# A change to a kernel

A Trainium2 kernel in raw Bass. Each change is traced through the code before it is run; then its result is given, and at the end why.

## The inputs

From the reference program:

~~~python
D_MODEL = 2048
BATCH = 1
SEQ = 256
DEPTH = 1
GRID_W = 64
NA_HEAD_DIM = 64
NA_WIDTH = D_MODEL // 2
NA_HEADS = NA_WIDTH // NA_HEAD_DIM
NA_WIN_ROWS = 8
NA_WIN_COLS = 16
HG_KEY_DIM = 128
HG_VAL_DIM = 128
HG_WIDTH = D_MODEL // 2
HG_HEADS = HG_WIDTH // HG_VAL_DIM
HG_KEY_WIDTH = HG_HEADS * HG_KEY_DIM
HG_CHUNK = 64
N_BRANCHES = 2
NORM_EPS = 1e-6
IN_COLS = 4 * NA_WIDTH + 3 * HG_KEY_WIDTH + 2 * HG_WIDTH + N_BRANCHES * D_MODEL
kernel_name = "hybrid_natten_hgrn2_gated_merge_encoder"
_drawn_inputs = setup_inputs
def setup_inputs(seed: int = 0) -> dict:
    key = jax.random.key(seed)
    ks = jax.random.split(key, 11)
    f32 = jnp.float32
    nrm = lambda k, s: jax.random.normal(k, s, f32)
    x = nrm(ks[0], (BATCH, SEQ, D_MODEL))
    norm_pre_w = 1.0 + 0.02 * nrm(ks[1], (DEPTH, D_MODEL))
    w_in = nrm(ks[2], (DEPTH, D_MODEL, IN_COLS)) * D_MODEL ** -0.5
    b_gate = 0.02 * nrm(ks[3], (DEPTH, N_BRANCHES * D_MODEL))
    na_rel_bias = 0.1 * nrm(ks[4], (DEPTH, NA_HEADS, 2 * NA_WIN_ROWS - 1, 2 * NA_WIN_COLS - 1))
    hg_lb_logits = 0.5 * nrm(ks[5], (DEPTH + 1, 2, HG_KEY_WIDTH))
    hg_norm_w = 1.0 + 0.02 * nrm(ks[6], (DEPTH, HG_WIDTH))
    w_branch = nrm(ks[7], (DEPTH, NA_WIDTH + HG_WIDTH, D_MODEL)) * NA_WIDTH ** -0.5
    w_out = nrm(ks[8], (DEPTH, D_MODEL, D_MODEL)) * D_MODEL ** -0.5
    norm_post_w = 1.0 + 0.02 * nrm(ks[9], (DEPTH, D_MODEL))
    return {"x": x, "norm_pre_w": norm_pre_w, "w_in": w_in, "b_gate": b_gate,
            "na_rel_bias": na_rel_bias, "hg_lb_logits": hg_lb_logits, "hg_norm_w": hg_norm_w,
            "w_branch": w_branch, "w_out": w_out, "norm_post_w": norm_post_w}
def setup_inputs(seed=0):
    import zlib
    import numpy as np
    out = dict(_drawn_inputs(seed))
    spreads = {}
    factors = {'b_gate': 8.0, 'na_rel_bias': 12.269, 'hg_norm_w': 11.446, 'norm_post_w': 11.275}
    for name, (base, spread) in spreads.items():
        noise = np.random.default_rng([zlib.crc32(name.encode()), seed]).standard_normal(out[name].shape)
        drawn = base * np.exp(spread * noise) if base else spread * noise
        out[name] = __import__('jax').numpy.asarray(drawn.astype(out[name].dtype))
    for name, factor in factors.items():
        out[name] = (out[name] * factor).astype(out[name].dtype)
    return out
~~~

## The kernel

This version passes the check below. Parts that the changes do not touch are left out, as marked.

~~~python
from contextlib import ExitStack
import concourse.bass as bass
from concourse import mybir
ALU = mybir.AluOpType
ACT = mybir.ActivationFunctionType
AX = mybir.AxisListType
F32 = mybir.dt.float32
F32R = mybir.dt.float32r
U32 = mybir.dt.uint32
P = 128
T = 256
D = 2048
KT = D // P
NG = 8
GRID_W = 64
ROWS = T // GRID_W
HEAD = 64
WIN_C = 16
BIAS_R, BIAS_C = 15, 31
EPS = 1e-6
NEG = -1e30
IN_SLOTS = 12
TAIL = 8
N_IN = NG * IN_SLOTS + TAIL
N_BR = D // P
LAST_BLOCK = 3
RAW = 4
HALVES = 4
SHARED_BLOCKS = ((0, 2), (0, 3), (1, 2))
LEVELS = 8
WARM_UP = 16
TURN_AHEAD = 8
NSLOT_Q, NSLOT_K, NSLOT_V, NSLOT_Z, NSLOT_F, NSLOT_B, NSLOT_HQ, NSLOT_I, NSLOT_HZ = range(9)
COL_TILE = [0, 8, 16, 24, 40, 48, 32, 56, 64]
GATE_TILE = 72
class Steps:
    def __init__(self, sem, per_group):
        self.sem, self.per_group, self.base, self.k = sem, per_group, 0, 0
    def begin(self, g):
        self.base, self.k = g * self.per_group, 0
    def resume(self, g):
        self.base = g * self.per_group
    def done(self, instruction):
        instruction.then_inc(self.sem, 1)
        self.k += 1
    def settle(self, engine, but=0):
        engine.wait_ge(self.sem, self.base + (self.k - but))
    def end(self):
        assert self.k == self.per_group, (self.k, self.per_group)
def encoder_layer(nc, x, norm_pre_w, w_in, b_gate, na_rel_bias, hg_lb_logits, hg_norm_w, w_branch,
# ... lines 51 to 54 left out
    with ExitStack() as ctx:
        def sb(name, shape, dt=F32):
            return ctx.enter_context(nc.sbuf_tensor(name, shape, dt))
        def sem(name):
            return ctx.enter_context(nc.semaphore(name))
        act_hl = sb("act_hl", [P, KT, 2 * T], F32R)
        branch_hl = sb("branch_hl", [P, 2 * NG, 2 * T], F32R)
        raw = sb("raw", [P, RAW, 2 * 1024])
        w_hi = sb("w_hi", [P, HALVES, 1024], F32R)
        w_lo = sb("w_lo", [P, HALVES, 1024], F32R)
        big = sb("big", [P, 32, T])
        gates = big
        x_tok = big[:, 0:16, :].rearrange("p (t a) c -> p t (a c)", t=2)
        xs_tok = big[:, 16:32, :].rearrange("p (t a) c -> p t (a c)", t=2)
        o_tok = xs_tok
        bias_t = sb("bias_t", [P, 2, 6 * GRID_W])
        part = sb("part", [P, 2, T])
        na = sb("na", [P, 5, T])
        na_q, na_k, na_v, na_z, na_th = (na[:, i, :] for i in range(5))
        v_tok = sb("v_tok", [P, 2, P])
        wide = sb("wide", [P, 4, 2 * T])
        prob, prob_t = wide[:, 0:2, :], wide[:, 2:4, :]
        hg = sb("hg", [P, 14, T])
        pre_f, suf_f, suf_b, pre_b, hq, key_f, key_b, key_s, i_feat, hz, hth, o_h, o_sq, rst_rows = (
            hg[:, i, :] for i in range(14))
        q_dec = sb("q_dec", [P, 2, T])
        k_dec = sb("k_dec", [P, 2, T])
        scores_t = sb("scores_t", [P, 4 * P])
        i_tok = sb("i_tok", [P, 2, P])
        block = sb("block", [P, 7, P])
        ones = sb("ones", [P, P])
        win = sb("win", [P, 2, GRID_W])
        vec_rows = sb("vec_rows", [88, P])
# ... lines 88 to 103 left out
        psum = ctx.enter_context(nc.psum_tensor("psum", [P, 8, 512], F32))
        bank = [psum[:, i, :] for i in range(8)]
        ps_s, ps_pt, ps_o, ps_tr = bank[0:4]
        ps_proj, ps_lvl = bank[4:6], bank[6:8]
# ... lines 108 to 113 left out
        tile_out = sem("tile_out")
# ... lines 115 to 118 left out
        setup_step = sem("setup_step")
        ss0_ready, msq_ready, rstd_ready = sem("ss0_ready"), sem("msq_ready"), sem("rstd_ready")
        xs_ready, xt_done, xhi_ready, xn_ready = (
            sem("xs_ready"), sem("xt_done"), sem("xhi_ready"), sem("xn_ready"))
        lbm_ready, lbe_ready = sem("lbm_ready"), sem("lbe_ready")
        bias_landed, bias_ready = sem("bias_landed"), sem("bias_ready")
        s_done, s_taken = sem("s_done"), sem("s_taken")
        max_ready, exp_ready, prob_ready = sem("max_ready"), sem("exp_ready"), sem("prob_ready")
        tr_done, tr_taken = sem("tr_done"), sem("tr_taken")
        pt_done, pt_taken = sem("pt_done"), sem("pt_taken")
        pv_done, nz_tanh = sem("pv_done"), sem("nz_tanh")
        oa_ready, oa_hi, oa_lo = sem("oa_ready"), sem("oa_hi"), sem("oa_lo")
        na_step = sem("na_step")
        f_tanh, b_tanh, hz_tanh = sem("f_tanh"), sem("b_tanh"), sem("hz_tanh")
        dec_ready, lvl_done, lvl_taken = sem("dec_ready"), sem("lvl_done"), sem("lvl_taken")
        hg_out, osq_ready, ms_done = sem("hg_out"), sem("osq_ready"), sem("ms_done")
        ms_ready, rst_ready, rst_spread, rst_turned = (
            sem("ms_ready"), sem("rst_ready"), sem("rst_spread"), sem("rst_turned"))
        ob_ready, ob_hi, ob_lo = sem("ob_ready"), sem("ob_hi"), sem("ob_lo")
        hg_step, ob_step = sem("hg_step"), sem("ob_step")
        gate_ready = sem("gate_ready")
# ... lines 140 to 143 left out
        scaled = sem("scaled")
        def wait(engine, semaphore, value):
            if isinstance(value, int) and value <= 0:
                return
            engine.wait_ge(semaphore, value)
        def loop(engine, start, end):
            return nc.Fori(start, end, engines=[engine.engine], hint_back_edge=True)
        def store(engine, t, c):
            engine.dma_start(out[0, t * P:(t + 1) * P, c * 512:(c + 1) * 512],
                             o_tok[:, t, c * 512:(c + 1) * 512]).then_inc(out_stored, 16)
        def tile_no(g, s):
            return g * IN_SLOTS + s
        def raw_count(n4, r):
            return n4 * 16 + 16
        def at(ap, i):
            if isinstance(i, int):
                return ap[:, i]
            return ap[:, bass.ds(i, 1)].rearrange("p a b -> p (a b)")
        def block_columns(ap, c):
            return ap[:, 512 * c:512 * (c + 1)] if isinstance(c, int) else ap[:, bass.ds(c * 512, 512)]
        def column(ap, i):
            return ap[:, i:i + 1] if isinstance(i, int) else ap[:, bass.ds(i, 1)]
        def pairs(ap, half):
            return ap.rearrange("p (n two h) -> p n two h", two=2, h=half)
        def both_tiles(ap):
            return bass.AP(ap.tensor, ap.offset, [list(ap.ap[0]), [3 * P, 2], [1, P]])
        blk = ctx.enter_context(nc.Block())
        @blk.sync
        def _(sp):
            def load(r, src, n):
                wait(sp, lo_ready, n * 2 - 2 * RAW + 2)
                dst = raw[:, r, :]
                k = src.shape[1]
                sp.dma_start(dst.rearrange("p (k c) -> p k c", k=k), src).then_inc(raw_landed[r], 16)
            def load_bias(g):
                wait(sp, s_taken, g * 2)
                for parity in range(2):
                    for a in range(2):
                        src = bass.AP(na_rel_bias.tensor,
                                      (g * 2 + a) * (BIAS_R * BIAS_C) + (5 - parity) * BIAS_C + 15 - (GRID_W - 1),
                                      [[1, GRID_W], [BIAS_C, 6], [1, GRID_W]])
                        dst = bias_t[GRID_W * parity:GRID_W * (parity + 1), a, :]
                        sp.dma_start(dst.rearrange("p (m c) -> p m c", m=6), src).then_inc(bias_landed, 16)
            def group(g):
                for s in range(IN_SLOTS):
                    if s == 1:
                        load_bias(g)
                    col = g + COL_TILE[s] if s < 9 else g * 3 + (GATE_TILE + s - 9)
                    cols = slice(col * P, col * P + P) if isinstance(g, int) else bass.ds(col * P, P)
                    load(s % RAW, w_in_v[:, :, cols], tile_no(g, s))
# ... lines 194 to 255 left out
            def mask_bias(g):
                pool.wait_ge(bias_landed, g * 64 + 64)
                v = bias_t[:, :, :].rearrange("p a (m c) -> p (a m) c", c=GRID_W)
                w = win[:, 0:1, :].to_broadcast([P, 12, GRID_W])
                nc.gpsimd.tensor_tensor(v, v, w, ALU.add).then_inc(bias_ready, 1)
            def power(g):
                pool.wait_ge(ms_ready, g + 1)
                nc.gpsimd.tensor_tensor(hg_rst, hg_ms, neg_half.to_broadcast([P, 2]), ALU.pow).then_inc(rst_ready, 1)
# ... lines 264 to 268 left out
            def out_power(t):
                pool.wait_ge(msq2_ready, t + 1)
                nc.gpsimd.tensor_tensor(rstd[:, t:t + 1], msq[:, t:t + 1], neg_half, ALU.pow).then_inc(rstd2_ready, 1)
            def add_scaled(i):
                t, c = SHARED_BLOCKS[i]
                pool.wait_ge(scaled, i + 1)
                v = block_columns(o_tok[:, t, :], c)
                nc.gpsimd.tensor_tensor(v, v, block_columns(x_tok[:, t, :], c), ALU.add).then_inc(pool_out_ready, 1)
# ... lines 277 to 282 left out
        def _(act):
            def split_hi(n, r, n4, h):
                if h == 0:
                    act.wait_ge(raw_landed[r], raw_count(n4, r))
                wait(act, half_used, n * 2 + h - HALVES + 1)
                nc.scalar.activation(w_hi[:, (2 * r + h) % HALVES, :], raw[:, r, 1024 * h:1024 * (h + 1)],
                                     ACT.Copy).then_inc(hi_ready, 1)
            def split_next(n, n4, r):
                r1, c1 = (r + 1) % RAW, n4 + (r + 1) // RAW
                split_hi(n + 1, r1, c1, 0)
                split_hi(n + 1, r1, c1, 1)
            def take_part(n, b):
                act.wait_ge(half_used, n * 2 + 2)
                nc.scalar.activation(part[:, b, :], ps_proj[b][:, T:2 * T], ACT.Copy).then_inc(part_ready, 1)
            def gate_tanh(i, n):
                act.wait_ge(tile_out, n + 1)
                v = at(gates, i)
                nc.scalar.activation(v, v, ACT.Tanh, scale=0.5, bias=column(half_bg, i)).then_inc(gate_ready, 1)
            def tanh_half(v, n, semaphore):
                act.wait_ge(tile_out, n + 1)
                nc.scalar.activation(v[0], v[1], ACT.Tanh, scale=0.5).then_inc(semaphore, 1)
            def exp_head(g, a):
                act.wait_ge(max_ready, g * 2 + a + 1)
                for u in range(2):
                    v = prob[:, a, u * T:(u + 1) * T]
                    i = 2 * a + u
                    nc.scalar.activation(v, v, ACT.Exp, bias=nmax[:, i:i + 1],
                                         accum_out=rsum[:, i:i + 1]).then_inc(exp_ready, 1)
            def take_prob_t(g, a):
                act.wait_ge(pt_done, g * 2 + a + 1)
                nc.scalar.activation(prob_t[:, a, :], ps_pt[:, :], ACT.Copy).then_inc(pt_taken, 1)
            def attention(g, s):
                n = tile_no(g, s)
                if s == 3:
                    exp_head(g, 0)
                if s == 4:
                    act.wait_ge(tr_done, g * 2 + 1)
                    nc.scalar.activation(v_tok[:, :, :].rearrange("p a b -> p (a b)"), ps_tr[:, 0:T],
                                         ACT.Copy).then_inc(tr_taken, 1)
                    tanh_half((na_th, na_z), n - 1, nz_tanh)
                    exp_head(g, 1)
                if s == 5:
                    tanh_half((pre_f, pre_f), n - 1, f_tanh)
                if s == 6:
                    take_prob_t(g, 0)
                    tanh_half((suf_b, suf_b), n - 1, b_tanh)
                if s == 7:
                    take_prob_t(g, 1)
                if s == 9:
                    act.wait_ge(tr_done, g * 2 + 2)
                    nc.scalar.activation(i_tok[:, :, :].rearrange("p a b -> p (a b)"), ps_tr[:, 0:T],
                                         ACT.Copy).then_inc(tr_taken, 1)
                    tanh_half((hth, hz), n - 1, hz_tanh)
                    act.wait_ge(oa_ready, g + 1)
                    nc.scalar.activation(at(branch_hl, g)[:, 0:T], na_th, ACT.Copy).then_inc(oa_hi, 1)
                if s == 10:
                    gate_tanh(g * 3, n - 1)
                if s == 11:
                    gate_tanh(g * 3 + 1, n - 1)
            def out_square(g):
                act.wait_ge(hg_out, g + 1)
                nc.scalar.activation(o_h, ps_lvl[0][:, 0:T], ACT.Copy)
                nc.scalar.activation(o_sq, ps_lvl[0][:, 0:T], ACT.Square).then_inc(osq_ready, 1)
            def hgrn_hi(g):
                act.wait_ge(ob_ready, g + 1)
                nc.scalar.activation(at(branch_hl, g + NG)[:, 0:T], o_h, ACT.Copy).then_inc(ob_hi, 1)
            def previous(g, s):
                if s == 0:
                    gate_tanh((g - 1) * 3 + 2, tile_no(g, -1))
                if s == 6:
                    out_square(g - 1)
                if s == 9:
                    hgrn_hi(g - 1)
            def group(g, first):
                for s in range(IN_SLOTS):
                    n, n4, r = tile_no(g, s), g * 3 + s // RAW, s % RAW
                    split_next(n, n4, r)
                    if not first:
                        previous(g, s)
                    elif s == 1:
                        act.wait_ge(lbm_ready, 1)
                        nc.scalar.activation(lb0, lb0, ACT.Exp)
                        nc.scalar.activation(lb1, lb1, ACT.Exp).then_inc(lbe_ready, 1)
                    attention(g, s)
                    take_part(n, s % 2)
            rows = ((0, hg_lb_logits.rearrange("l d (h c) -> (l d h) c", c=P)),
                    (32, b_gate.rearrange("o (h c) -> (o h) c", c=P)),
                    (64, norm_pre_w.rearrange("o (h c) -> (o h) c", c=P)),
                    (80, hg_norm_w.rearrange("o (h c) -> (o h) c", c=P)))
            for r0, src in rows:
                act.dma_start(vec_rows[r0:r0 + src.shape[0], :], src).then_inc(vec_landed, 16)
            act.wait_ge(x0_landed, 16)
# ... lines 375 to 380 left out
            act.wait_ge(vec_turned, 1)
            nc.scalar.activation(vec[:, :], ps_tr[:, 0:88], ACT.Copy).then_inc(vec_ready, 1)
            split_hi(0, 0, 0, 1)
            act.wait_ge(vec_ready, 1)
# ... lines 385 to 392 left out
                n = tile_no(NG, t)
                split_next(n, n // RAW, n % RAW)
                if t > 0:
                    gate_tanh(3 * NG + t - 1, n - 1)
                previous(NG, t)
                take_part(n, t % 2)
            gate_tanh(3 * NG + TAIL - 1, tile_no(NG, TAIL - 1))
            hgrn_hi(NG - 1)
            def take_branch(n, b, j):
                act.wait_ge(half_used, n * 2 + 1)
                wait(act, y_sum, j)
                nc.scalar.activation(part[:, 0, :], ps_proj[b][:, T:2 * T], ACT.Copy).then_inc(part_ready, 1)
                act.wait_ge(half_used, n * 2 + 2)
                nc.scalar.activation(part[:, 1, :], ps_lvl[b][:, T:2 * T], ACT.Copy).then_inc(part_ready, 1)
            def split_y(j, b):
                act.wait_ge(y_sum, j + 1)
                nc.scalar.activation(at(act_hl, j)[:, 0:T], y_sums[b], ACT.Copy,
                                     scale=0.5).then_inc(y_hi, 1)
            act.wait_ge(tile_out, N_IN)
            act.wait_ge(pv_done, NG)
            act.dma_start(post_w, norm_post_w.partition_broadcast(P)).then_inc(tail_landed, 16)
# ... lines 414 to 427 left out
            def block_square(c, t, early=0):
                act.wait_ge(half_used, c * (2 * RAW) + (2 * (N_IN + N_BR + RAW) - early))
                nc.scalar.activation(hg[:, 2 * t:2 * t + 2, :].rearrange("p a b -> p (a b)"), at(psum, c * 2 + t),
                                     ACT.Square, accum_out=column(ssq, c + 4 * t)).then_inc(block_sq, 1)
# ... lines 432 to 439 left out
            def scale(i):
                t, c = SHARED_BLOCKS[i]
                act.wait_ge(rstd2_ready, t + 1)
                v = block_columns(o_tok[:, t, :], c)
                nc.scalar.activation(v, v, ACT.Copy, scale=rstd[:, t:t + 1]).then_inc(scaled, 1)
# ... lines 445 to 455 left out
        def _(dve):
            na_s, hg_s, ob_s = Steps(na_step, 3), Steps(hg_step, 2 * 2 + 1 + 1 + 4 * (LEVELS - 1)), Steps(ob_step, 2)
            def split_lo(n, r, h):
                dve.wait_ge(hi_ready, n * 2 + h + 1)
                i = (2 * r + h) % HALVES
                nc.vector.tensor_tensor(w_lo[:, i, :], raw[:, r, 1024 * h:1024 * (h + 1)],
                                        w_hi[:, i, :].bitcast(F32), ALU.subtract).then_inc(lo_ready, 1)
            def split_next(n, r):
                split_lo(n + 1, (r + 1) % RAW, 0)
                split_lo(n + 1, (r + 1) % RAW, 1)
            def take_tile(n, b, dst):
                dve.wait_ge(part_ready, n + 1)
                if dst is na_q:
                    dst = na_q.rearrange("p (r c) -> p r c", c=GRID_W)[:, :, ::-1]
                    src = ps_proj[b][:, 0:T].rearrange("p (r c) -> p r c", c=GRID_W)
                    prt = part[:, b, :].rearrange("p (r c) -> p r c", c=GRID_W)
                else:
                    src, prt = ps_proj[b][:, 0:T], part[:, b, :]
                nc.vector.tensor_tensor(dst, src, prt, ALU.add).then_inc(tile_out, 1)
            def scores_and_max(g, a):
                dve.wait_ge(s_done, g * 2 + a + 1)
                if a == 0:
                    dve.wait_ge(bias_ready, g + 1)
                bias = bass.AP(bias_t[:, :, :].tensor, a * 6 * GRID_W, [[12 * GRID_W, P], [2 * GRID_W, 2], [1, T]])
                pv = prob[:, a, :].rearrange("p (u k) -> p u k", u=2)
                nc.vector.scalar_tensor_tensor(out=pv, in0=ps_s[:, :].rearrange("p (u k) -> p u k", u=2),
                                               scalar=HEAD ** -0.5, in1=bias, op0=ALU.mult,
                                               op1=ALU.add).then_inc(s_taken, 1)
                dve.wait_ge(s_taken, g * 2 + a + 1)
                nc.vector.tensor_reduce(nmax[:, 2 * a:2 * a + 2], pv, AX.X, ALU.max,
                                        negate=True).then_inc(max_ready, 1)
            def normalise(g, a):
                dve.wait_ge(exp_ready, g * 4 + 2 * a + 2)
                na_s.done(nc.vector.reciprocal(rinv[:, 2 * a:2 * a + 2], rsum[:, 2 * a:2 * a + 2]))
                na_s.settle(dve)
                for u in range(2):
                    v = prob[:, a, u * T:(u + 1) * T]
                    ins = nc.vector.tensor_scalar(v, v, rinv[:, 2 * a + u:2 * a + u + 1], None, ALU.mult)
                ins.then_inc(prob_ready, 1)
            def gate_constants(v, key, semaphore, g, direction):
                dve.wait_ge(semaphore, g + 1)
                i = g + 8 * direction
                hg_s.done(nc.vector.tensor_scalar(key, v, column(half_shut, i), column(half_open, i),
                                                  ALU.mult, ALU.add))
                hg_s.done(nc.vector.tensor_scalar(v, v, column(half_open, i), column(mid, i), ALU.mult, ALU.add))
            def grow(half):
                def bc(ap, side, pos):
                    return pairs(ap, half)[:, :, side, pos:pos + 1].to_broadcast([P, T // (2 * half), half])
                for i, (dst, side, src) in enumerate((
                        (suf_f, 0, bc(pre_f, 1, half - 1)), (pre_b, 1, bc(suf_b, 0, 0)),
                        (pre_f, 1, bc(pre_f, 0, half - 1)), (suf_b, 0, bc(suf_b, 1, 0)))):
                    if i >= 2:
                        hg_s.settle(dve, but=1)
                    d = pairs(dst, half)[:, :, side, :]
                    hg_s.done(nc.vector.tensor_tensor(d, d, src, ALU.mult))
            def decayed(g, level):
                half, b = 1 << level, level % 2
                hg_s.settle(dve)
                if level > 0:
                    dve.wait_ge(dec_ready, g * 8 + level)
                    grow(half // 2)
                    hg_s.settle(dve)
                for dst, side, v, w in ((q_dec, 1, hq, pre_f), (q_dec, 0, hq, suf_b),
                                        (k_dec, 0, key_f, suf_f), (k_dec, 1, key_b, pre_b)):
                    ins = nc.vector.tensor_tensor(*(pairs(i, half)[:, :, side, :] for i in (dst[:, b, :], v, w)),
                                                  ALU.mult)
                ins.then_inc(dec_ready, 1)
            def take_and_decay(g, level):
                dve.wait_ge(lvl_done, g * 8 + level + 1)
                src = ps_lvl[level % 2]
                if level == LEVELS - 1:
                    nc.vector.tensor_copy(scores_t[:, P:3 * P], src[:, 0:T]).then_inc(lvl_taken, 1)
                    hg_s.end()
                    return
                data = src[:, 0:T].rearrange("p (a t) -> p a t", a=2)
                if level == 0:
                    hg_s.done(nc.vector.tensor_copy(both_tiles(scores_t[:, :]), data))
                    data = src[:, T:2 * T].rearrange("p (a t) -> p a t", a=2)
                else:
                    dve.wait_ge(lvl_taken, g * 8 + level)
                decayed(g, level + 1)
                mask = block[:, level:level + 1, :].bitcast(U32).to_broadcast([P, 2, P])
                nc.vector.copy_predicated(both_tiles(scores_t[:, :]), mask, data).then_inc(lvl_taken, 1)
            def attention(g, s):
                if s == 3:
                    na_s.begin(g)
                    scores_and_max(g, 0)
                if s == 4:
                    scores_and_max(g, 1)
                    normalise(g, 0)
                if s == 5:
                    normalise(g, 1)
                if s == 6:
                    hg_s.begin(g)
                    gate_constants(pre_f, key_f, f_tanh, g, 0)
                if s == 7:
                    gate_constants(suf_b, key_b, b_tanh, g, 1)
                    nc.vector.memset(suf_f, 1.0)
                    nc.vector.memset(pre_b, 1.0)
                    hg_s.settle(dve)
                    hg_s.done(nc.vector.tensor_tensor(key_s, key_f, key_b, ALU.add))
                if s == 8:
                    dve.wait_ge(nz_tanh, g + 1)
                    na_s.done(nc.vector.scalar_tensor_tensor(out=na_th, in0=na_th, scalar=1.0, in1=na_z,
                                                             op0=ALU.add, op1=ALU.mult))
                    dve.wait_ge(pv_done, g + 1)
                    na_s.settle(dve)
                    v = na_th.rearrange("p (r c) -> p r c", c=GRID_W)
                    o = ps_o[:, 0:T].rearrange("p (r c) -> p r c", c=GRID_W)[:, :, ::-1]
                    nc.vector.scalar_tensor_tensor(out=v, in0=v, scalar=0.5, in1=o, op0=ALU.mult,
                                                   op1=ALU.mult).then_inc(oa_ready, 1)
                    dve.wait_ge(tile_out, tile_no(g, NSLOT_HQ + 1))
                    decayed(g, 0)
                if s >= 9:
                    take_and_decay(g, s - 9)
                if s == 10:
                    dve.wait_ge(oa_hi, g + 1)
                    nc.vector.tensor_tensor(at(branch_hl, g)[:, T:2 * T], na_th,
                                            at(branch_hl, g)[:, 0:T].bitcast(F32), ALU.subtract).then_inc(oa_lo, 1)
            def mean_square(g):
                dve.wait_ge(ms_done, g + 1)
                nc.vector.tensor_scalar(hg_ms, ps_lvl[1][:, 0:2], 1.0 / P, EPS, ALU.mult, ALU.add).then_inc(ms_ready, 1)
                dve.wait_ge(rst_ready, g + 1)
                for i in range(2):
                    ins = nc.vector.tensor_scalar(rst_rows[:, i * P:(i + 1) * P], ones[:, :], hg_rst[:, i:i + 1], None,
                                                  ALU.mult)
                ins.then_inc(rst_spread, 1)
            def hgrn_out(g):
                ob_s.begin(g)
                dve.wait_ge(hz_tanh, g + 1)
                ob_s.done(nc.vector.scalar_tensor_tensor(out=hth, in0=hth, scalar=1.0, in1=hz, op0=ALU.add,
                                                         op1=ALU.mult))
                dve.wait_ge(rst_turned, g + 1)
                ob_s.done(nc.vector.scalar_tensor_tensor(out=o_h, in0=o_h, scalar=column(half_hgw, g),
                                                         in1=ps_lvl[1][:, 0:T],
                                                         op0=ALU.mult, op1=ALU.mult))
                ob_s.settle(dve)
                ob_s.end()
                nc.vector.tensor_tensor(o_h, o_h, hth, ALU.mult).then_inc(ob_ready, 1)
            def hgrn_lo(g):
                dve.wait_ge(ob_hi, g + 1)
                nc.vector.tensor_tensor(at(branch_hl, g + NG)[:, T:2 * T], o_h,
                                        at(branch_hl, g + NG)[:, 0:T].bitcast(F32), ALU.subtract).then_inc(ob_lo, 1)
            def previous(g, s):
                if s == 0:
                    hg_s.resume(g - 1)
                if s < 5:
                    take_and_decay(g - 1, 3 + s)
                if s == 7:
                    mean_square(g - 1)
                if s == 8:
                    hgrn_out(g - 1)
                if s == 10:
                    hgrn_lo(g - 1)
            k = 0
            def link(ins):
                nonlocal k
                ins.then_inc(setup_step, 1)
                k += 1
                dve.wait_ge(setup_step, k)
            def gate_set_up():
                dve.wait_ge(vec_ready, 1)
                link(nc.vector.tensor_tensor(lb_m, vec[:, 0:16], vec[:, 16:32], ALU.max))
                nc.vector.tensor_tensor(lb0, vec[:, 0:16], lb_m, ALU.subtract)
                nc.vector.tensor_tensor(lb1, vec[:, 16:32], lb_m, ALU.subtract).then_inc(lbm_ready, 1)
                nc.vector.tensor_scalar(half_bg, vec[:, 32:64], 0.5, None, ALU.mult)
                nc.vector.tensor_scalar(half_hgw, vec[:, 80:88], 0.5, None, ALU.mult).then_inc(vec_ready, 1)
# ... lines 623 to 630 left out
            def level_masks():
                dve.wait_ge(const_step, 3 + 14)
                for level in range(1, 7):
                    same = block[:, level, :]
                    if level < 6:
                        ins = nc.vector.tensor_tensor(same, block[:, level + 1, :], same, ALU.subtract)
                    else:
                        ins = nc.vector.tensor_scalar(same, same, -1.0, 1.0, ALU.mult, ALU.add)
                    ins.then_inc(masks_ready, 1)
            tile_dst = [na_q, na_k, na_v, na_z, pre_f, suf_b, hq, i_feat, hz]
            def group(g, first):
                for s in range(IN_SLOTS):
                    split_next(tile_no(g, s), s % RAW)
                    if not first:
                        previous(g, s)
                    elif s == 1:
                        gate_set_up()
                    elif s == 2:
                        level_masks()
                    attention(g, s)
                    dst = tile_dst[s] if s < 9 else at(gates, g * 3 + (s - 9))
                    take_tile(tile_no(g, s), s % 2, dst)
            dve.wait_ge(ss0_ready, 1)
            nc.vector.tensor_scalar(msq[:, 0:1], ssq[:, 0:1], 1.0 / D, EPS, ALU.mult, ALU.add).then_inc(msq_ready, 1)
            dve.wait_ge(x1_landed, 16)
            link(nc.vector.tensor_tensor_reduce(out=xs_tok[:, 1, D // 2:D], in0=x_tok[:, 1, D // 2:D],
                                                in1=x_tok[:, 1, D // 2:D], scale=1.0, scalar=0.0, op0=ALU.mult,
                                                op1=ALU.add, accum_out=ssq[:, 3:4]))
            dve.wait_ge(ss0_ready, 2)
# ... lines 660 to 666 left out
            for i in range(KT):
                if i % 2 == 0:
                    dve.wait_ge(xhi_ready, i + 2)
                nc.vector.scalar_tensor_tensor(out=act_hl[:, i, T:2 * T],
                                               in0=turn_bank[i // 2][:, (i % 2) * T:(i % 2 + 1) * T],
                                               scalar=vec[:, 64 + i:65 + i], in1=act_hl[:, i, 0:T].bitcast(F32),
                                               op0=ALU.mult, op1=ALU.subtract).then_inc(xn_ready, 1)
            dve.wait_ge(lo_ready, 2)
            group(0, True)
            with loop(dve, 1, NG) as g:
                group(g, False)
            for t in range(TAIL):
                n = tile_no(NG, t)
                split_next(n, n % RAW)
                previous(NG, t)
                take_tile(n, t % 2, gates[:, 3 * NG + t, :])
            hgrn_out(NG - 1)
            hgrn_lo(NG - 1)
            dve.wait_ge(gate_ready, 4 * NG)
            def merge(b, j):
                ya, yb = hz, hth
                for i, (y, ps) in enumerate(((ya, ps_proj[b]), (yb, ps_lvl[b]))):
                    dve.wait_ge(part_ready, j * 2 + (N_IN + i + 1))
                    nc.vector.tensor_tensor(y, ps[:, 0:T], part[:, i, :], ALU.add).then_inc(y_step, 1)
                for i, y in enumerate((ya, yb)):
                    dve.wait_ge(y_step, j * 4 + i + 1)
                    nc.vector.scalar_tensor_tensor(out=y, in0=at(gates, j + N_BR * i), scalar=1.0, in1=y,
                                                   op0=ALU.add, op1=ALU.mult).then_inc(y_step, 1)
                dve.wait_ge(y_step, j * 4 + 4)
                nc.vector.tensor_tensor(y_sums[b], ya, yb, ALU.add).then_inc(y_sum, 1)
            def split_y(j, b):
                dve.wait_ge(y_hi, j + 1)
                nc.vector.scalar_tensor_tensor(out=at(act_hl, j)[:, T:2 * T], in0=y_sums[b], scalar=0.5,
                                               in1=at(act_hl, j)[:, 0:T].bitcast(F32), op0=ALU.mult,
                                               op1=ALU.subtract).then_inc(y_ready, 1)
            for r in range(RAW):
                split_next(N_IN + r, r)
# ... lines 704 to 712 left out
            def weigh(c, t):
                dve.wait_ge(block_sq, c * 2 + t + 1)
                nc.vector.tensor_tensor(block_columns(o_tok[:, t, :], c), at(psum, c * 2 + t),
                                        block_columns(post_w, c), ALU.mult).then_inc(out_taken, 1)
# ... lines 717 to 724 left out
            def out_mean_square(t):
                dve.wait_ge(block_sq, 2 * LAST_BLOCK + t + 1)
                nc.vector.tensor_reduce(ssum[:, t:t + 1], ssq[:, 4 * t:4 * t + 4], AX.X, ALU.add).then_inc(fin_step, 1)
                dve.wait_ge(fin_step, t + 1)
                nc.vector.tensor_scalar(msq[:, t:t + 1], ssum[:, t:t + 1], 1.0 / D, EPS, ALU.mult,
                                        ALU.add).then_inc(msq2_ready, 1)
            def add_residual(t, c):
                v = block_columns(o_tok[:, t, :], c)
                nc.vector.scalar_tensor_tensor(out=v, in0=v, scalar=rstd[:, t:t + 1],
                                               in1=block_columns(x_tok[:, t, :], c), op0=ALU.mult,
                                               op1=ALU.add).then_inc(out_ready, 1)
# ... lines 736 to 749 left out
        def _(pe):
# ... lines 751 to 769 left out
            def turn_x(k0):
                if turn_bank[k0 // 2] is ps_tr:
                    pe.wait_ge(vec_ready, 1)
                for k in (k0, k0 + 1):
                    for t in range(2):
                        if k == 0:
                            pe.wait_ge(xs_ready, t + 1)
                        ins = nc.tensor.transpose(turn_bank[k // 2][:, (k % 2) * T + t * P:(k % 2) * T + (t + 1) * P],
                                                  xs_tok[:, t, k * P:(k + 1) * P], block[:, 0, :])
                ins.then_inc(xt_done, 1)
            def head_scores(g, a):
                pe.wait_ge(tile_out, tile_no(g, NSLOT_K + 1))
                wait(pe, s_taken, g * 2 + a)
                rows = slice(HEAD * a, HEAD * (a + 1))
                for u in range(2):
                    t = 1 - u
                    ins = nc.tensor.matmul(ps_s[:, u * T:(u + 1) * T], na_q[rows, t * P:(t + 1) * P], na_k[rows, :],
                                           start=True, stop=True)
                ins.then_inc(s_done, 1)
            def turn(v, g, i):
                wait(pe, tr_taken, g * 2 + i)
                for t in range(2):
                    ins = nc.tensor.transpose(ps_tr[:, t * P:(t + 1) * P], v[:, t * P:(t + 1) * P], block[:, 0, :])
                ins.then_inc(tr_done, 1)
            def turn_prob(g, a):
                pe.wait_ge(prob_ready, g * 2 + a + 1)
                wait(pe, pt_taken, g * 2 + a)
                for kt in range(2):
                    for t in range(2):
                        u = 1 - t
                        ins = nc.tensor.transpose(ps_pt[:, kt * T + t * P:kt * T + (t + 1) * P],
                                                  prob[:, a, u * T + kt * P:u * T + (kt + 1) * P], block[:, 0, :])
                ins.then_inc(pt_done, 1)
            def head_out(g, a):
                pe.wait_ge(pt_taken, g * 2 + a + 1)
                pe.wait_ge(tr_taken, g * 2 + 1)
                wait(pe, oa_ready, g)
                for kt in range(2):
                    ins = nc.tensor.matmul(ps_o[HEAD * a:HEAD * (a + 1), 0:T], v_tok[:, kt, HEAD * a:HEAD * (a + 1)],
                                           prob_t[:, a, kt * T:(kt + 1) * T], start=(kt == 0), stop=(kt == 1))
                if a == 1:
                    ins.then_inc(pv_done, 1)
            def level_scores(g, level):
                pe.wait_ge(dec_ready, g * 8 + level + 1)
                wait(pe, lvl_taken, g * 8 + level - 1)
                dst, b = ps_lvl[level % 2], level % 2
                if level == 0:
                    wait(pe, osq_ready, g)
                if level == 1:
                    wait(pe, ob_ready, g)
                for i in range(2):
                    j = 1 - i if level == LEVELS - 1 else i
                    ins = nc.tensor.matmul(dst[:, i * P:(i + 1) * P], k_dec[:, b, i * P:(i + 1) * P],
                                           q_dec[:, b, j * P:(j + 1) * P], start=True, stop=True)
                if level == 0:
                    for i in range(2):
                        c = slice(i * P, (i + 1) * P)
                        ins = nc.tensor.matmul(dst[:, T + i * P:T + (i + 1) * P], key_s[:, c], hq[:, c],
                                               start=True, stop=True)
                ins.then_inc(lvl_done, 1)
            def hgrn_sum(g):
                pe.wait_ge(lvl_taken, g * 8 + 8)
                pe.wait_ge(tr_taken, g * 2 + 2)
                for i in range(2):
                    ins = nc.tensor.matmul(ps_lvl[0][:, 0:T], i_tok[:, i, :], scores_t[:, i * T:(i + 1) * T],
                                           start=(i == 0), stop=(i == 1))
                ins.then_inc(hg_out, 1)
            def square_sum(g):
                pe.wait_ge(osq_ready, g + 1)
                for i in range(2):
                    ins = nc.tensor.matmul(ps_lvl[1][:, i:i + 1], o_sq[:, i * P:(i + 1) * P], ones[:, 0:1],
                                           start=True, stop=True)
                ins.then_inc(ms_done, 1)
            def turn_rst(g):
                pe.wait_ge(rst_spread, g + 1)
                for i in range(2):
                    c = slice(i * P, (i + 1) * P)
                    ins = nc.tensor.transpose(ps_lvl[1][:, c], rst_rows[:, c], block[:, 0, :])
                ins.then_inc(rst_turned, 1)
            def attention(g, s):
                if s == 2:
                    head_scores(g, 0)
                if s == 3:
                    pe.wait_ge(tile_out, tile_no(g, NSLOT_V + 1))
                    turn(na_v, g, 0)
                    head_scores(g, 1)
                if s == 5:
                    turn_prob(g, 0)
                if s == 6:
                    turn_prob(g, 1)
                    head_out(g, 0)
                if s == 7:
                    head_out(g, 1)
                if s == 8:
                    pe.wait_ge(tile_out, tile_no(g, NSLOT_I + 1))
                    turn(i_feat, g, 1)
                if s >= 8:
                    level_scores(g, s - 8)
            def previous(g, s):
                if s < 4:
                    level_scores(g - 1, 4 + s)
                if s == 5:
                    hgrn_sum(g - 1)
                if s == 6:
                    square_sum(g - 1)
                if s == 7:
                    turn_rst(g - 1)
# ... lines 877 to 880 left out
                    def between():
                        if s == 0:
                            if not first:
                                attention(g - 1, IN_SLOTS - 1)
                        else:
                            if not first:
                                previous(g, s - 1)
                            attention(g, s - 1)
# ... lines 889 to 907 left out
            def branch(n, r, j):
                if isinstance(j, int) and j < 2:
                    pe.wait_ge(tile_out, N_IN - 1 + j)
                else:
                    pe.wait_ge(y_sum, j - 1)
                project(n, r, [ps_proj[r % 2], ps_lvl[r % 2]], branch_hl, lambda: pe.wait_ge(ob_lo, NG))
# ... lines 914 to 919 left out
            def out_sums(c, t, r, h):
                for kk in range(2):
                    k = 4 * r + 2 * h + kk
                    w, i = slice(kk * 512, (kk + 1) * 512), (2 * r + h) % HALVES
                    hi, lo = act_hl[:, k, t * P:(t + 1) * P], act_hl[:, k, T + t * P:T + (t + 1) * P]
                    o = at(psum, c * 2 + t)
                    nc.tensor.matmul(o, hi, w_hi[:, i, w], start=(k == 0), stop=False)
                    nc.tensor.matmul(o, hi, w_lo[:, i, w], start=False, stop=False)
                    ins = nc.tensor.matmul(o, lo, w_hi[:, i, w], start=False, stop=(k == KT - 1))
                return ins
            def column_block(c):
                for r in range(RAW):
                    for h in range(2):
                        pe.wait_ge(lo_ready, c * (2 * RAW) + (2 * (N_IN + N_BR + r) + h + 1))
                        pe.wait_ge(y_ready, 4 * r + 2 * h + 2)
                        if not (c is LAST_BLOCK and r == RAW - 1):
                            for t in range(2):
                                ins = out_sums(c, t, r, h)
                            ins.then_inc(half_used, 1)
# ... lines 939 to 945 left out
_INS = ["x", "norm_pre_w", "w_in", "b_gate", "na_rel_bias", "hg_lb_logits", "hg_norm_w", "w_branch", "w_out",
        "norm_post_w"]
def kernel(**inputs):
# ... lines 949 to 953 left out
    for name in _INS:
        a = _np.ascontiguousarray(inputs[name])
        arrays[f"in_{name}"] = a
        args.append(nc.dram_tensor(f"in_{name}", a.shape, mybir.dt.from_np(a.dtype), kind="ExternalInput").ap())
    out = nc.dram_tensor("out_0", (1, T, D), F32, kind="ExternalOutput").ap()
# ... lines 959 to 962 left out
~~~

## The check

Each version is built for the chip and then run in the instruction-level simulator with its race detector on. The run must end, and the outputs must be finite and agree with the reference within bounds. A version can fail by a data race, a semaphore race, a deadlock, NaN or inf, wrong values, a read of memory that it has not written, or a refusal by the build. The simulator fills memory that was never written with NaN and refuses most reads of bytes that still belong to an earlier tile. The race detector takes semaphore waits and drains, with what follows from them, as order. Queue order serves between TensorE's matmuls and transposes, except in the row-tile case below; on another engine it does not order a compute instruction's write after an earlier compute instruction's read, whatever the distance. It also counts as data races, when nothing orders them, two engines on one PSUM bank and 32-partition quadrant, reads included; two matmuls from different row tiles of one tiling mode into one bank and quadrant; and two Pool instructions in which different Q7 cores both read or both write the same 16 partitions, the cores being counted from each operand's start partition. A wait on an engine's compute instruction covers its earlier compute instructions. Most reads of SBUF or PSUM bytes last written under another tensor's name are refused, padding included.

## Change 1, to the kernel above

~~~diff
--- before.py
+++ after.py
@@ -59,6 +59,7 @@
             return ctx.enter_context(nc.semaphore(name))
         act_hl = sb("act_hl", [P, KT, 2 * T], F32R)
         branch_hl = sb("branch_hl", [P, 2 * NG, 2 * T], F32R)
+        qk_hi, qk_lo = branch_hl[:, NG - 1, :], branch_hl[:, 2 * NG - 1, :]
         raw = sb("raw", [P, RAW, 2 * 1024])
         w_hi = sb("w_hi", [P, HALVES, 1024], F32R)
         w_lo = sb("w_lo", [P, HALVES, 1024], F32R)
@@ -74,11 +75,12 @@
         v_tok = sb("v_tok", [P, 2, P])
         wide = sb("wide", [P, 4, 2 * T])
         prob, prob_t = wide[:, 0:2, :], wide[:, 2:4, :]
-        hg = sb("hg", [P, 14, T])
+        hg = sb("hg", [P, 15, T])
         pre_f, suf_f, suf_b, pre_b, hq, key_f, key_b, key_s, i_feat, hz, hth, o_h, o_sq, rst_rows = (
             hg[:, i, :] for i in range(14))
-        q_dec = sb("q_dec", [P, 2, T])
-        k_dec = sb("k_dec", [P, 2, T])
+        decay = hg[:, 13:15, :]
+        dec_hi = sb("dec_hi", [P, 2, T], F32R)
+        dec_lo = sb("dec_lo", [P, 2, T], F32R)
         scores_t = sb("scores_t", [P, 4 * P])
         i_tok = sb("i_tok", [P, 2, P])
         block = sb("block", [P, 7, P])
@@ -122,6 +124,7 @@
             sem("xs_ready"), sem("xt_done"), sem("xhi_ready"), sem("xn_ready"))
         lbm_ready, lbe_ready = sem("lbm_ready"), sem("lbe_ready")
         bias_landed, bias_ready = sem("bias_landed"), sem("bias_ready")
+        qk_hi_ready, qk_lo_ready = sem("qk_hi_ready"), sem("qk_lo_ready")
         s_done, s_taken = sem("s_done"), sem("s_taken")
         max_ready, exp_ready, prob_ready = sem("max_ready"), sem("exp_ready"), sem("prob_ready")
         tr_done, tr_taken = sem("tr_done"), sem("tr_taken")
@@ -130,7 +133,8 @@
         oa_ready, oa_hi, oa_lo = sem("oa_ready"), sem("oa_hi"), sem("oa_lo")
         na_step = sem("na_step")
         f_tanh, b_tanh, hz_tanh = sem("f_tanh"), sem("b_tanh"), sem("hz_tanh")
-        dec_ready, lvl_done, lvl_taken = sem("dec_ready"), sem("lvl_done"), sem("lvl_taken")
+        dec_ready, dec_hi_ready, dec_lo_ready = sem("dec_ready"), sem("dec_hi_ready"), sem("dec_lo_ready")
+        lvl_done, lvl_taken = sem("lvl_done"), sem("lvl_taken")
         hg_out, osq_ready, ms_done = sem("hg_out"), sem("osq_ready"), sem("ms_done")
         ms_ready, rst_ready, rst_spread, rst_turned = (
             sem("ms_ready"), sem("rst_ready"), sem("rst_spread"), sem("rst_turned"))
@@ -311,8 +315,16 @@
             def take_prob_t(g, a):
                 act.wait_ge(pt_done, g * 2 + a + 1)
                 nc.scalar.activation(prob_t[:, a, :], ps_pt[:, :], ACT.Copy).then_inc(pt_taken, 1)
+            def decay_hi(g, level):
+                act.wait_ge(dec_ready, g * 8 + level + 1)
+                wait(act, lvl_done, g * 8 + level)
+                nc.scalar.activation(dec_hi[:, :, :], decay, ACT.Copy).then_inc(dec_hi_ready, 1)
             def attention(g, s):
                 n = tile_no(g, s)
+                if s == 2:
+                    act.wait_ge(tile_out, tile_no(g, NSLOT_K + 1))
+                    nc.scalar.activation(qk_hi, na[:, 0:2, :].rearrange("p a b -> p (a b)"),
+                                         ACT.Copy).then_inc(qk_hi_ready, 1)
                 if s == 3:
                     exp_head(g, 0)
                 if s == 4:
@@ -365,6 +377,10 @@
                         nc.scalar.activation(lb1, lb1, ACT.Exp).then_inc(lbe_ready, 1)
                     attention(g, s)
                     take_part(n, s % 2)
+                    if s >= 8:
+                        decay_hi(g, s - 8)
+                    elif s < 4 and not first:
+                        decay_hi(g - 1, 4 + s)
             rows = ((0, hg_lb_logits.rearrange("l d (h c) -> (l d h) c", c=P)),
                     (32, b_gate.rearrange("o (h c) -> (o h) c", c=P)),
                     (64, norm_pre_w.rearrange("o (h c) -> (o h) c", c=P)),
@@ -396,6 +412,8 @@
                     gate_tanh(3 * NG + t - 1, n - 1)
                 previous(NG, t)
                 take_part(n, t % 2)
+                if t < 4:
+                    decay_hi(NG - 1, 4 + t)
             gate_tanh(3 * NG + TAIL - 1, tile_no(NG, TAIL - 1))
             hgrn_hi(NG - 1)
             def take_branch(n, b, j):
@@ -509,17 +527,22 @@
                     d = pairs(dst, half)[:, :, side, :]
                     hg_s.done(nc.vector.tensor_tensor(d, d, src, ALU.mult))
             def decayed(g, level):
-                half, b = 1 << level, level % 2
+                half = 1 << level
                 hg_s.settle(dve)
+                wait(dve, dec_lo_ready, g * 8 + level)
                 if level > 0:
-                    dve.wait_ge(dec_ready, g * 8 + level)
                     grow(half // 2)
                     hg_s.settle(dve)
+                q_dec, k_dec = decay[:, 0, :], decay[:, 1, :]
                 for dst, side, v, w in ((q_dec, 1, hq, pre_f), (q_dec, 0, hq, suf_b),
                                         (k_dec, 0, key_f, suf_f), (k_dec, 1, key_b, pre_b)):
-                    ins = nc.vector.tensor_tensor(*(pairs(i, half)[:, :, side, :] for i in (dst[:, b, :], v, w)),
+                    ins = nc.vector.tensor_tensor(*(pairs(i, half)[:, :, side, :] for i in (dst, v, w)),
                                                   ALU.mult)
                 ins.then_inc(dec_ready, 1)
+            def decay_lo(g, level):
+                dve.wait_ge(dec_hi_ready, g * 8 + level + 1)
+                nc.vector.tensor_tensor(dec_lo[:, :, :], decay, dec_hi[:, :, :].bitcast(F32),
+                                        ALU.subtract).then_inc(dec_lo_ready, 1)
             def take_and_decay(g, level):
                 dve.wait_ge(lvl_done, g * 8 + level + 1)
                 src = ps_lvl[level % 2]
@@ -537,6 +560,10 @@
                 mask = block[:, level:level + 1, :].bitcast(U32).to_broadcast([P, 2, P])
                 nc.vector.copy_predicated(both_tiles(scores_t[:, :]), mask, data).then_inc(lvl_taken, 1)
             def attention(g, s):
+                if s == 2:
+                    dve.wait_ge(qk_hi_ready, g + 1)
+                    nc.vector.tensor_tensor(qk_lo, na[:, 0:2, :].rearrange("p a b -> p (a b)"), qk_hi.bitcast(F32),
+                                            ALU.subtract).then_inc(qk_lo_ready, 1)
                 if s == 3:
                     na_s.begin(g)
                     scores_and_max(g, 0)
@@ -576,6 +603,7 @@
                 dve.wait_ge(ms_done, g + 1)
                 nc.vector.tensor_scalar(hg_ms, ps_lvl[1][:, 0:2], 1.0 / P, EPS, ALU.mult, ALU.add).then_inc(ms_ready, 1)
                 dve.wait_ge(rst_ready, g + 1)
+                dve.wait_ge(dec_lo_ready, g * 8 + 8)
                 for i in range(2):
                     ins = nc.vector.tensor_scalar(rst_rows[:, i * P:(i + 1) * P], ones[:, :], hg_rst[:, i:i + 1], None,
                                                   ALU.mult)
@@ -650,6 +678,10 @@
                     attention(g, s)
                     dst = tile_dst[s] if s < 9 else at(gates, g * 3 + (s - 9))
                     take_tile(tile_no(g, s), s % 2, dst)
+                    if s >= 8:
+                        decay_lo(g, s - 8)
+                    elif s < 4 and not first:
+                        decay_lo(g - 1, 4 + s)
             dve.wait_ge(ss0_ready, 1)
             nc.vector.tensor_scalar(msq[:, 0:1], ssq[:, 0:1], 1.0 / D, EPS, ALU.mult, ALU.add).then_inc(msq_ready, 1)
             dve.wait_ge(x1_landed, 16)
@@ -680,6 +712,8 @@
                 split_next(n, n % RAW)
                 previous(NG, t)
                 take_tile(n, t % 2, gates[:, 3 * NG + t, :])
+                if t < 4:
+                    decay_lo(NG - 1, 4 + t)
             hgrn_out(NG - 1)
             hgrn_lo(NG - 1)
             dve.wait_ge(gate_ready, 4 * NG)
@@ -778,13 +812,15 @@
                                                   xs_tok[:, t, k * P:(k + 1) * P], block[:, 0, :])
                 ins.then_inc(xt_done, 1)
             def head_scores(g, a):
-                pe.wait_ge(tile_out, tile_no(g, NSLOT_K + 1))
+                pe.wait_ge(qk_lo_ready, g + 1)
                 wait(pe, s_taken, g * 2 + a)
                 rows = slice(HEAD * a, HEAD * (a + 1))
                 for u in range(2):
                     t = 1 - u
-                    ins = nc.tensor.matmul(ps_s[:, u * T:(u + 1) * T], na_q[rows, t * P:(t + 1) * P], na_k[rows, :],
-                                           start=True, stop=True)
+                    q, k, dst = slice(t * P, (t + 1) * P), slice(T, 2 * T), ps_s[:, u * T:(u + 1) * T]
+                    nc.tensor.matmul(dst, qk_hi[rows, q], qk_hi[rows, k], start=True, stop=False)
+                    nc.tensor.matmul(dst, qk_hi[rows, q], qk_lo[rows, k], start=False, stop=False)
+                    ins = nc.tensor.matmul(dst, qk_lo[rows, q], qk_hi[rows, k], start=False, stop=True)
                 ins.then_inc(s_done, 1)
             def turn(v, g, i):
                 wait(pe, tr_taken, g * 2 + i)
@@ -810,17 +846,19 @@
                 if a == 1:
                     ins.then_inc(pv_done, 1)
             def level_scores(g, level):
-                pe.wait_ge(dec_ready, g * 8 + level + 1)
+                pe.wait_ge(dec_lo_ready, g * 8 + level + 1)
                 wait(pe, lvl_taken, g * 8 + level - 1)
-                dst, b = ps_lvl[level % 2], level % 2
+                dst = ps_lvl[level % 2]
                 if level == 0:
                     wait(pe, osq_ready, g)
                 if level == 1:
                     wait(pe, ob_ready, g)
                 for i in range(2):
                     j = 1 - i if level == LEVELS - 1 else i
-                    ins = nc.tensor.matmul(dst[:, i * P:(i + 1) * P], k_dec[:, b, i * P:(i + 1) * P],
-                                           q_dec[:, b, j * P:(j + 1) * P], start=True, stop=True)
+                    d, q, k = dst[:, i * P:(i + 1) * P], slice(j * P, (j + 1) * P), slice(i * P, (i + 1) * P)
+                    nc.tensor.matmul(d, dec_hi[:, 1, k], dec_hi[:, 0, q], start=True, stop=False)
+                    nc.tensor.matmul(d, dec_hi[:, 1, k], dec_lo[:, 0, q], start=False, stop=False)
+                    ins = nc.tensor.matmul(d, dec_lo[:, 1, k], dec_hi[:, 0, q], start=False, stop=True)
                 if level == 0:
                     for i in range(2):
                         c = slice(i * P, (i + 1) * P)
~~~

### Trace

1. The hunks, in order:
   - `qk_hi`, `qk_lo` become views of `branch_hl` slots 7 and 15.
   - `hg` grows from 14 to 15 slots. `decay` is slots 13 and 14, and slot 13 is also `rst_rows`. `q_dec` and `k_dec` give way to `dec_hi` and `dec_lo`, F32R `[P, 2, T]`.
   - New semaphores: `qk_hi_ready`, `qk_lo_ready`, `dec_hi_ready`, `dec_lo_ready`.
   - ACT: `decay_hi`, a copy to `qk_hi` at s == 2, calls at s >= 8, at s < 4 and in the tail.
   - DVE: `decayed` writes the single `decay` and waits on `dec_lo_ready`; `decay_lo`, the `qk_lo` subtraction, and a wait in `mean_square` are added.
   - PE: `head_scores` and `level_scores` use three F32R products each. Their waits change to `qk_lo_ready` and `dec_lo_ready`.

2. Space. Printed tensors after the change, in bytes per partition: `act_hl`, `branch_hl`, `raw`, `big` 4 x 32768 = 131072; `w_hi` + `w_lo` 32768; `bias_t` 3072; `part` 2048; `na` 5120; `v_tok` 1024; `wide` 8192; `hg` 15360; `dec_hi` + `dec_lo` 4096; `scores_t` 2048; `i_tok` 1024; `block` 3584; `ones`, `win`, `vec_rows` 1536. The sum is 210944. The Trainium skill's SBUF page gives about 208 KiB usable, so about 1,900 remain for allocations in lines left out. The names visible elsewhere (`vec` 352, `half_bg` 128, the `lb` and `mid` vectors, statistics) come to about 1100. The growth is 1024. It fits on this evidence, but lines 88 to 103 are left out and the margin is thin.

3. Who writes `qk_hi` before it is read? ACT at s = 2 waits `tile_out >= 12g + 2`, so tiles 0 and 1 (`na_q`, `na_k`) have been taken. DVE waits `qk_hi_ready >= g + 1`, which also orders its read of `na` after its own `take_tile` writes. PE waits `qk_lo_ready >= g + 1`. All accesses use the name `branch_hl`.

4. Is `qk_hi` overwritten too soon in the next group? ACT waited for `max_ready >= 2g + 2` at s = 4. That increment follows DVE's wait on `s_done >= 2g + 2`, hence both heads' matmuls and, before them, DVE's subtraction. DVE waited on the same `s_done` before the next `qk_lo` write and before `na_q` is retaken. Closed.

5. Does the alias collide with branch results? `at(branch_hl, g)` reaches slot 7 only at g = 7, s = 9, after `oa_ready`. That descends from `pv_done`, and so from `s_done` 16. DVE writes its second half at s = 10, later still. Slot 15 is written by `hgrn_hi(7)` and `hgrn_lo(7)` in the tail, after `ob_ready`. At g = 6 the slots are 6 and 14. No other printed use touches 7 or 15 earlier.

6. `head_scores` in PSUM: for u = 0, start, middle and stop go to columns 0:256; then u = 1 starts in 256:512. The first group is complete when the second `start` clears the bank's bits, and the PSUM page says data stays. Heads 0 and 1 use rows 0:64 and 64:128, which are different row tiles in one bank. `wait(pe, s_taken, g * 2 + a)` puts DVE's read, and through `s_done` all six head 0 matmuls, before head 1. Closed.

7. The levels, first trip g = 0. DVE s = 8: `decayed(0, 0)` raises `dec_ready` to 1. ACT after `take_part(8)`: `decay_hi(0, 0)` raises `dec_hi_ready` to 1. DVE after `take_tile(8)`: `decay_lo` raises `dec_lo_ready` to 1. PE in s = 9's `between` waits for 1 and runs level 0. Tile 8 is already projected by then, so `take_part(8)` does not depend on that wait.
   DVE s = 9 waits `lvl_done >= 1`, then `dec_lo_ready >= 1`, writes level 1 and raises `dec_ready` to 2. ACT takes part 9 and then waits for 2. PE has done level 0 inside tile 9's `between` and can finish tile 9. No cycle appears.

8. Group boundary: DVE s = 11 makes level 3 with `decay_lo(g, 3)`. At the next group's s = 0, PE runs `attention(g - 1, 11)`, level 3, and DVE runs `take_and_decay(g - 1, 3)`, making level 4, matched by `decay_hi` and `decay_lo(g - 1, 4 + 0)`. At s = 3 both name level 7; PE uses it in s = 4's `between`, and DVE takes it at s = 4. The first group skips s < 4, as it skips `previous`. The tail has t = 0..3 giving levels 4..7 of group 7, bringing `dec_lo_ready` to 64. PE's tail lines are left out; the forecast does not guess at them.

9. Middle trip g = 3, level 5, for overwrites. `decayed` waits `dec_lo_ready >= 29`: level 4's subtraction has read `decay`, and ACT's copy came before it. The removed wait `dec_ready >= 29` protected DVE's reads of `pre_f`, `suf_b` and the others from `grow`. Is that lost? `dec_lo_ready` 29 follows `dec_hi_ready` 29, which follows ACT's wait on `dec_ready` 29, so the order remains.
   `dec_hi` is rewritten after `lvl_done >= 29`, when PE has read level 4, and PE had waited for DVE's subtraction. `dec_lo` follows from `dec_hi_ready` 30, which carries that same `lvl_done`. Level 0 of a group waits `lvl_done >= 8g` likewise.

10. Slot 13 shared with `rst_rows`: `mean_square(g)` waits `dec_lo_ready >= 8g + 8`, so the last ACT and DVE reads of `decay` are finished. `turn_rst(g)` reads on PE; `hgrn_out(g)` waits `rst_turned >= g + 1` at s = 8 in `previous`, ahead of `decayed(g + 1, 0)` in `attention` of the same s. That exact order closes the reuse.

11. `level_scores` PSUM: each i is start, middle, stop over 128 columns, sequentially. Level 0 then writes columns 256:512 with FP32 `key_s` and `hq`. All use 128 rows, hence one row tile, and queue order serves. Bank exchange with DVE and ACT keeps `lvl_taken`, `osq_ready` and `ob_ready`. In the products, `dec_hi[:, 1]` is k stationary and `dec_hi[:, 0]` is q moving, matching the old operands; at level 7, j = 1 - i is kept through `q`.

12. Values: hi·hi + hi·lo + lo·hi omits only lo·lo, the scheme `out_sums` already uses. In scores, q is reversed within rows in both halves because they are copied from `na_q`. The first `start=True` matmul of each group overwrites stale bits. Engines are legal: the copies and subtractions work from SBUF to SBUF, and only PE writes these products. F32R operands of 64 rows starting at partition 64 are new; the skill names starts 0/32/64/96 as tile positions and states no F32R exception.

13. Weighing: no certain fault was met. The riskiest access is `decayed` rewriting the now single `decay`, closed by `wait(dve, dec_lo_ready, g * 8 + level)`. Next is slot 13, closed by the `mean_square` wait and `rst_turned`. Remaining doubts are the thin space margin and the 64-row F32R matmul at build. The forecast is a pass.

Verdict before the run: it passes the check (chance of passing: 84 in 100).

### Result

The version passed the check.

## Why change 1 passed

A near version was refused by the build:

~~~text
AssertionError: a register-held lhsT / LDWEIGHTS address is not supported with float32r operands
  line 790, in project: between()
  line 929, in between: attention(g, s - 1)
  line 892, in attention: head_scores(g, 0)
  line 824, in head_scores: nc.tensor.matmul(dst, qk_hi[rows, q], qk_hi[rows, k], start=True, stop=False)
~~~

From that version to this one:

~~~diff
--- before.py
+++ after.py
@@ -60,4 +60,5 @@
         act_hl = sb("act_hl", [P, KT, 2 * T], F32R)
         branch_hl = sb("branch_hl", [P, 2 * NG, 2 * T], F32R)
+        qk_hi, qk_lo = branch_hl[:, NG - 1, :], branch_hl[:, 2 * NG - 1, :]
         raw = sb("raw", [P, RAW, 2 * 1024])
         w_hi = sb("w_hi", [P, HALVES, 1024], F32R)
@@ -163,6 +164,4 @@
                 return ap[:, i]
             return ap[:, bass.ds(i, 1)].rearrange("p a b -> p (a b)")
-        def qk_parts(g):
-            return at(branch_hl, g), at(branch_hl, g + NG)
         def block_columns(ap, c):
             return ap[:, 512 * c:512 * (c + 1)] if isinstance(c, int) else ap[:, bass.ds(c * 512, 512)]
@@ -325,5 +324,5 @@
                 if s == 2:
                     act.wait_ge(tile_out, tile_no(g, NSLOT_K + 1))
-                    nc.scalar.activation(qk_parts(g)[0], na[:, 0:2, :].rearrange("p a b -> p (a b)"),
+                    nc.scalar.activation(qk_hi, na[:, 0:2, :].rearrange("p a b -> p (a b)"),
                                          ACT.Copy).then_inc(qk_hi_ready, 1)
                 if s == 3:
@@ -564,5 +563,4 @@
                 if s == 2:
                     dve.wait_ge(qk_hi_ready, g + 1)
-                    qk_hi, qk_lo = qk_parts(g)
                     nc.vector.tensor_tensor(qk_lo, na[:, 0:2, :].rearrange("p a b -> p (a b)"), qk_hi.bitcast(F32),
                                             ALU.subtract).then_inc(qk_lo_ready, 1)
@@ -818,5 +816,4 @@
                 wait(pe, s_taken, g * 2 + a)
                 rows = slice(HEAD * a, HEAD * (a + 1))
-                qk_hi, qk_lo = qk_parts(g)
                 for u in range(2):
                     t = 1 - u
~~~

In both versions the halves are the operands of `head_scores`, where `qk_hi[rows, q]` and `qk_lo[rows, q]` are stationary. The near version took them from `qk_parts(g)`, that is `at(branch_hl, g)` and `at(branch_hl, g + NG)`. In the rolled loop `g` is a register, so `at` slices with `bass.ds`, and the build stopped at the first matmul of `head_scores` there: "a register-held lhsT / LDWEIGHTS address is not supported with float32r operands". The rule comes from the message. Here `branch_hl[:, NG - 1, :]` and `branch_hl[:, 2 * NG - 1, :]` fix slots 7 and 15, so no stationary address depends on `g`. In `level_scores`, `dec_hi` and `dec_lo` are fixed too.

The price is one scratch pair rewritten by every group, in slots that later hold results. ACT's next `qk_hi` write follows `max_ready >= 2g + 2`, and DVE's next `qk_lo` write follows `s_done >= 2g + 2`, so both heads' matmuls are over. Slot 7 takes its result at g = 7, s = 9, behind `oa_ready`, which follows `pv_done`; slot 15 takes its result in the tail. The single `decay` is held by `wait(dve, dec_lo_ready, g * 8 + level)`, and its slot shared with `rst_rows` by `dve.wait_ge(dec_lo_ready, g * 8 + 8)`.

The trace in hindsight. The forecast was right. Steps 4, 5, 9 and 10 decided it: they order every reuse of slots 7 and 15, `decay`, `dec_hi`, `dec_lo` and `rst_rows`. Recounted: 210944 bytes printed and about 1,900 left; `dec_lo_ready` 29 for g = 3, level 5, and 64 at the end. The gap is that steps 3 and 12 clear the operands without asking whether a stationary address is register-held, the one thing the near version's build refused. The result settles step 13's doubts about space and 64-row float32r operands for this build and simulator; a chip was not run. Step 2's fit rested partly on left-out allocations, and step 8 left PE's tail lines open.

To carry over. When matmul operands become float32r inside a register-driven loop, check that each stationary slice has a fixed address. If that makes one buffer serve every group, find the waits that finish its last reads before each rewrite.
